# A change to a kernel

A Trainium2 kernel in raw Bass. Each change is traced through the code before it is run; then its result is given, and at the end why.

## The inputs

From the reference program:

~~~python
D_MODEL = 2048
BATCH = 1
SEQ = 256
DEPTH = 1
DEC_BATCH = 8
DEC_SEQ = 4
PAST_LEN = 2048
PAGE_SIZE = 128
N_META = 16
D_CONV = D_MODEL
CONV_W = 3
GLA_HEADS = 4
GLA_DK = D_MODEL // 2 // GLA_HEADS
GLA_DV = D_MODEL // GLA_HEADS
GLA_HK = GLA_HEADS * GLA_DK
GLA_HV = GLA_HEADS * GLA_DV
GATE_RANK = 16
GATE_NORM = 16.0
CHUNK = 64
D_FF = 4 * D_MODEL
ALPHA = (2 * DEPTH) ** 0.25
BETA = (8 * DEPTH) ** -0.25
EPS = 1e-5
SPLITS = (D_CONV, D_CONV, D_CONV, GLA_HK, GLA_HK, GLA_HV, GLA_HV, GATE_RANK, D_MODEL, D_MODEL)
D_IN_PROJ = D_CONV * 3 + GLA_HK * 2 + GLA_HV * 2 + GATE_RANK + D_MODEL * 2
kernel_name = 'gated_conv_gla_hybrid_step'
_drawn_inputs = setup_inputs
def setup_inputs(seed: int = 0) -> dict:
    key = jax.random.key(seed)
    ks = jax.random.split(key, 20)
    f32 = jnp.float32
    n = lambda k, shape, s: jax.random.normal(k, shape, f32) * s
    return {
        'x_prompt': n(ks[0], (BATCH, SEQ, D_MODEL), 1.0),
        'x_sample': n(ks[1], (DEC_BATCH, DEC_SEQ, D_MODEL), 1.0),
        'state_conv': n(ks[2], (DEPTH, DEC_BATCH, CONV_W - 1, D_CONV), 1.0),
        'state_gla': n(ks[3], (DEPTH, DEC_BATCH, GLA_HEADS, GLA_DK, GLA_DV), 1.0),
        'meta': n(ks[4], (N_META, D_MODEL), 1.0),
        'ln_in_w': 1.0 + n(ks[5], (D_MODEL,), 0.02),
        'ln_in_b': n(ks[6], (D_MODEL,), 0.02),
        'w_in': n(ks[7], (DEPTH, D_MODEL, D_IN_PROJ), D_MODEL ** -0.5),
        'conv_w': n(ks[8], (DEPTH, CONV_W, D_CONV), CONV_W ** -0.5),
        'w_a2': n(ks[9], (DEPTH, GATE_RANK, GLA_HK), GATE_RANK ** -0.5),
        'b_a2': n(ks[10], (DEPTH, GLA_HK), 0.1),
        'gn_w': 1.0 + n(ks[11], (DEPTH, GLA_DV), 0.02),
        'w_o': n(ks[12], (DEPTH, D_MODEL, D_MODEL), BETA * D_MODEL ** -0.5),
        'ln1_w': 1.0 + n(ks[13], (DEPTH, D_MODEL), 0.02),
        'ln1_b': n(ks[14], (DEPTH, D_MODEL), 0.02),
        'w1': n(ks[15], (DEPTH, D_MODEL, D_FF), D_MODEL ** -0.5),
        'w2': n(ks[16], (DEPTH, D_FF, D_MODEL), BETA * D_FF ** -0.5),
        'ln2_w': 1.0 + n(ks[17], (DEPTH, D_MODEL), 0.02),
        'ln2_b': n(ks[18], (DEPTH, D_MODEL), 0.02),
    }
def setup_inputs(seed=0):
    import zlib
    import numpy as np
    out = dict(_drawn_inputs(seed))
    spreads = {}
    factors = {'gn_w': 8.0, 'ln1_b': 2.674, 'ln2_w': 2.819, 'ln2_b': 2.841}
    for name, (base, spread) in spreads.items():
        noise = np.random.default_rng([zlib.crc32(name.encode()), seed]).standard_normal(out[name].shape)
        drawn = base * np.exp(spread * noise) if base else spread * noise
        out[name] = __import__('jax').numpy.asarray(drawn.astype(out[name].dtype))
    for name, factor in factors.items():
        out[name] = (out[name] * factor).astype(out[name].dtype)
    return out
~~~

## The kernel

This version passes the check below. Parts that the changes do not touch are left out, as marked.

~~~python
from contextlib import ExitStack
import concourse.bass as bass
from concourse import mybir
F32 = mybir.dt.float32
F32R = mybir.dt.float32r
BF16 = mybir.dt.bfloat16
ALU = mybir.AluOpType
ACT = mybir.ActivationFunctionType
AX_X = mybir.AxisListType.X
P = 128
D = 2048
KT = D // P
META, SEQ = 16, 256
NSEQ, DSEQ = 8, 4
DEC = NSEQ * DSEQ
PROMPT = META + SEQ
T = PROMPT + DEC
N = T - META
HEADS, DK, DV = 4, 256, 512
DT = DK // P
# ... lines 21 to 26 left out
NB = GW // P
UK = 2
UNITS = KT // UK
SLOTS = 4
HG = 8
CHUNK = 128
# ... lines 33 to 41 left out
P_INW, P_INB, P_LW, P_LB, P_BA, P_GN, P_CW = 0, 16, 32, 48, 64, 72, 76
P_ALL = P_CW + CW * KT
# ... lines 44 to 55 left out
GATE_AFTER = {1: range(0, 4), 2: range(4, 6), 3: range(6, 8), 4: range(8, 10), 5: range(10, 12), 6: range(12, KT)}
WA_LO = 32
WA_W = WA_LO + RANK
# ... lines 59 to 69 stand in the diff
    w_in, w_o, w1, w2 = w_in[0], w_o[0], w1[0], w2[0]
    with ExitStack() as ctx:
        scope = [ctx]
        def sb(name, shape, dt=F32):
            return scope[-1].enter_context(nc.sbuf_tensor(name, shape, dt))
        def sem(name):
            return ctx.enter_context(nc.semaphore(name))
# ... lines 77 to 84 left out
        params = sb("params", [P, P_ALL])
# ... lines 86 to 92 left out
        stage = sb("stage", [P, NB, N])
# ... lines 94 to 97 left out
        block_mask = sb("block_mask", [P, 4, BLOCK], BF16)
        segmask = sb("segmask", [P, NSEQ])
        carry = sb("carry", [P, T], BF16)
# ... lines 101 to 108 stand in the diff
                got = alloc()
                scope.pop()
            return got
# ... lines 112 to 115 left out
        xrow, wa1, wa1_parts, a1_low, hf, prow, strow, stats_in, unused, sums = phase(start_buffers)
        def head_buffers():
            return dict(
                lev=sb("lev", [P, 4, DT, T]), eb=sb("eb", [P, DT, T]), kh=sb("kh", [P, DT, T]),
                bT=sb("bT", [P, DT, T]), qh=sb("qh", [P, DT, CHUNK]), prod=sb("prod", [P, 4, CHUNK]),
                ktok=sb("ktok", [P, 2, DT, P]), kst=sb("kst", [P, DT, 96], F32R), vst=sb("vst", [P, NB, 96], F32R),
                V=sb("V", [P, NB, T]), F=sb("F", [P, NB, N]), kt2=sb("kt2", [16, DT, P]),
                kstk=sb("kstk", [96, DT, P]), kms=sb("kms", [96, 2, DT, P], F32R), tmpA=sb("tmpA", [P, CHUNK]),
                onT=sb("onT", [P, NB, N]), QK=sb("QK", [P, NB, T]), A=sb("A", [P, NB, T]), B=sb("B", [P, NB, T]),
                vtok=sb("vtok", [P, 3, DV]), vstk=sb("vstk", [96, DV], F32R), att=sb("att", [P, 3, CHUNK]),
                S=sb("S", [P, DT, DV]), S0=sb("S0", [P, S0_SLOTS, DT, DV]), uD=sb("uD", [P, NB, NSEQ, 6]),
                tails=sb("tails", [P, NB, 18]), ebl=sb("ebl", [P, DT, 11]),
                ss=sb("ss", [P, 3]), rs=sb("rs", [P, 3]), ms=sb("ms", [P, 3]))
        hb = phase(head_buffers)
        lev, eb, kh, bT, qh, prod, ktok, kst, vst = (hb[k] for k in "lev eb kh bT qh prod ktok kst vst".split())
        V, Fs, kt2, kstk, kms, tmpA, onT, QK = (hb[k] for k in "V F kt2 kstk kms tmpA onT QK".split())
        A, B, vtok, vstk, att, S, S0, uD = (hb[k] for k in "A B vtok vstk att S S0 uD".split())
# ... lines 133 to 149 stand in the diff
        x_hi_flat, x_lo_flat = (x[:, :, :].rearrange("p k t -> p (k t)") for x in (x_hi, x_lo))
        ln_hi, ln_lo, ln_parts = x_hi_flat[0:2, 0:D], x_hi_flat[0:2, D:2 * D], x_lo_flat[0:5, 0:D]
        bank = [ctx.enter_context(nc.psum_tensor(f"bank{n}", [P, 512], F32)) for n in range(NB)]
        gbank = [ctx.enter_context(nc.psum_tensor(f"gbank{n}", [P, 512], F32)) for n in range(4)]
# ... lines 154 to 160 left out
        g_full = [sem(f"g_full{n}") for n in range(4)]
        g_free = [sem(f"g_free{n}") for n in range(4)]
# ... lines 163 to 172 left out
        const_ready = sem("const_ready")
# ... lines 174 to 188 left out
        eb_ready = sem("eb_ready")
        kd_ready = sem("kd_ready")
        kdecay_ready = sem("kdecay_ready")
# ... lines 192 to 200 stand in the diff
        ebl_ready = sem("ebl_ready")
        vst_ready = sem("vst_ready")
        kms_ready = sem("kms_ready")
# ... lines 204 to 214 left out
        att_ready = sem("att_ready")
        sc1_ready = sem("sc1_ready")
        s0_landed = [sem(f"s0_landed{s}") for s in range(S0_SLOTS)]
        s0_stored = [sem(f"s0_stored{s}") for s in range(S0_SLOTS)]
# ... lines 219 to 221 left out
        tail_stored = sem("tail_stored")
        fhi_ready = sem("fhi_ready")
        f_ready = sem("f_ready")
# ... lines 225 to 259 left out
        def g_filled(h, k, use):
            return g_index(h, k, use) + 1
# ... lines 262 to 277 left out
        def split_hi(act, g, i, with_k=None):
# ... lines 279 to 289 left out
            nc.scalar.activation(w_hi[:, s, :, :], raw[:, s, :, :], ACT.Copy).then_inc(hi_ready, 1)
        def split_lo(dve, g, i):
            s = i % SLOTS
            dve.wait_ge(hi_ready, UNITS * g + i + 1)
            nc.vector.tensor_tensor(w_lo[:, s, :, :], raw[:, s, :, :], w_hi[:, s, :, :].bitcast(F32),
                                    ALU.subtract).then_inc(lo_ready, 1)
# ... lines 296 to 336 left out
        def row_transposes(pe, first, g, free=None):
# ... lines 338 to 347 left out
        def _(sp):
# ... lines 349 to 372 left out
            for h in range(HEADS):
                for j, first in enumerate([CC, None, WV, CX, CB, WGA, WG, WGB]):
# ... lines 375 to 377 left out
                    for i in range(UNITS):
                        s, rows = i % SLOTS, slice(i * UK * P, (i + 1) * UK * P)
# ... lines 380 to 400 left out
            for s in range(S0_SLOTS):
                sp.wait_ge(s0_stored[s], 1 + 16 * HEADS * len(range(s, NSEQ, S0_SLOTS)))
# ... lines 403 to 405 left out
        def _(pe):
# ... lines 407 to 452 left out
            def level(h, k, c, c0, w, entries, use):
                pe.wait_ge(g_free[k], g_available(h, k, use))
                for m, buf in enumerate(entries):
                    out = gbank[k][0:w, m * w:(m + 1) * w]
                    for d in range(DT):
                        ks = QK[:, DT + d, c0:c0 + w] if buf is None else lev[:, buf, d, c0:c0 + w]
                        qs = QK[:, d, c0:c0 + w] if buf is None else ks
                        last = nc.tensor.matmul(out, ks, qs, start=(d == 0), stop=(d == DT - 1))
                return last
            def block_levels(h, c, entries, use, out):
                pe.wait_ge(g_free[c], g_available(h, c, use))
                for m, buf in enumerate(entries):
                    for d in range(DT):
                        for r in range(0, CHUNK, BLOCK):
                            cols = slice(c * CHUNK + r, c * CHUNK + r + BLOCK)
                            ks = QK[:, DT + d, cols] if buf is None else lev[:, buf, d, cols]
                            qs = QK[:, d, cols] if buf is None else ks
# ... lines 470 to 483 left out
                        .then_inc(g_full[1 + d], 1)
            def seq_read(h, i):
# ... lines 486 to 499 stand in the diff
                for n in range(NB):
                    last = transpose(src[0](n), src[1](n), rows)
                last.then_inc(g_full[k], 1)
            def o_transposed(h, c):
# ... lines 504 to 514 stand in the diff
                    return None
                def after(unit):
                    if unit in READ_AFTER:
                        m = READ_AFTER.index(unit)
                        if m < len(PIECE_SEQS[j]):
                            seq_read(h, PIECE_SEQS[j][m])
                            seq_write(h, PIECE_SEQS[j][m])
# ... lines 522 to 535 left out
            def seq_write(h, i):
                pe.wait_ge(kms_ready, NSEQ * h + i + 1)
                state_update(h, f"d{i}", kms[:, i % 2, :, :], vstk[:, :])
            for h in range(HEADS):
                for j in range(HG):
# ... lines 541 to 552 left out
                    if j == 2:
# ... lines 554 to 558 left out
                        level(h, 2, 2, 2 * CHUNK, 48, [None, 0, 1, 2], "lev_a2").then_inc(g_full[2], 1)
# ... lines 560 to 594 left out
                    if j == 5:
                        pe.wait_ge(att_ready, 3 * h + 3)
# ... lines 597 to 668 left out
        def _(act):
# ... lines 670 to 680 left out
            def normalise_half(i, q):
                c = slice(q * (D // 2), (q + 1) * (D // 2))
                nc.scalar.activation(xrow[:, i, c], xrow[:, i, c], ACT.Identity, bias=nbias[:, i:i + 1],
                                     scale=rstd[:, i:i + 1]).then_inc(rows_ready[i], 1)
# ... lines 685 to 688 left out
            nc.scalar.activation(params[:, :], gbank[0][:, 0:P_ALL], ACT.Copy).then_inc(g_free[0], 1)
            split_hi(act, 0, 0)
            act.wait_ge(g_full[1], 1)
            nc.scalar.activation(stT[:, :, :], gbank[1][:, 0:16 * KT], ACT.Copy).then_inc(g_free[1], 1)
            act.wait_ge(g_free[0], 1)
            for i in range(UNITS):
                for k in (UK * i, UK * i + 1):
# ... lines 696 to 699 left out
                    nc.scalar.activation(hf[:, k % HF_SLOTS, :], gbank[n][:, 0:T], ACT.Identity,
                                         bias=params[:, P_INB + k:P_INB + k + 1],
                                         scale=params[:, P_INW + k:P_INW + k + 1]).then_inc(g_free[n], 1)
# ... lines 703 to 708 left out
                if i == 2:
                    act.wait_ge(wa1_landed, 16)
                    act.wait_ge(const_ready, 1)
                    nc.scalar.activation(wa1_parts[:, :, 0:RANK], wa1[:, :, 0:RANK], ACT.Copy).then_inc(wa1_split, 1)
            act.wait_ge(g_full[3], 1)
            nc.scalar.activation(a1_low[:, :], gbank[3][WA_LO:WA_W, 0:T], ACT.Copy).then_inc(a1_low_ready, 1)
            def evacuate(g, dst, func, scale=1.0):
                for n in range(NB):
                    act.wait_ge(bank_full, banks_full(g, n))
                    nc.scalar.activation(dst(n), bank[n][:, 0:dst(n).shape[-1]], func,
                                         scale=(scale if n < DT else 1.0)).then_inc(bank_free[n], 1)
            def normalise(h, c, k, use, rows, summed=None):
                o = gbank[k] if summed is None else summed
                act.wait_ge(g_full[k], g_filled(h, k, use))
                nc.scalar.activation(junk[0:rows, :], o[0:rows, :], ACT.Square,
                                     accum_out=ss[0:rows, c:c + 1]).then_inc(ss_ready, 1)
                act.wait_ge(rs_ready, 3 * h + c + 1)
                if summed is None:
                    act.wait_ge(g_full[2], g_filled(h, 2, f"s{c}"))
                dst = vtok[0:rows, c, :] if summed is None else o2_low[:, :]
                nc.scalar.activation(dst, o[0:rows, :], ACT.Copy,
                                     scale=rs[0:rows, c:c + 1]).then_inc(g_free[k], 1)
            def rows_back(h, k, use, w, skip, at):
                act.wait_ge(g_full[k], g_filled(h, k, use))
                for n in range(NB):
                    last = nc.scalar.activation(onT[:, n, at:at + w - skip], gbank[k][:, n * w + skip:(n + 1) * w],
                                                ACT.Copy, scale=params[:, P_GN + n:P_GN + n + 1])
                last.then_inc(g_free[k], 1)
# ... lines 737 to 748 stand in the diff
                act.dma_start(gla_sample[0, i, bass.ds(h, 1), :, :].rearrange("o (d p) v -> p (o d) v", p=P),
                              S0[:, s, :, :]).then_inc(s0_stored[s], 16)
            def merged_hi(k):
                act.wait_ge(m_ready, HEADS if k == HEADS - 1 else HEADS - 1)
                nc.scalar.activation(f_hi[:, NB * k:NB * (k + 1), :], mix[:, NB * k:NB * (k + 1), :], ACT.Copy)\
                    .then_inc(fhi_ready, 1)
            def head(h, final=False):
                for j in range(HG):
# ... lines 757 to 764 stand in the diff
                            rows_back(h, 0, "o1T", CHUNK, 0, CHUNK - META)
                        if j == 1 and i > SLOTS:
                            exp_level(h, i - SLOTS - 1)
                        if j == 3 and i < 7:
                            lv = i - SLOTS
                            act.wait_ge(dist_ready, 7 * h + 4 + lv + 1)
                            nc.scalar.activation(lev[:, lv, :, 0:2 * CHUNK], lev[:, lv, :, 0:2 * CHUNK], ACT.Exp,
                                                 scale=1.0 / 16).then_inc(exp_ready, 1)
                    for i in range(SLOTS - 1):
                        split_hi(act, g + 1, i, with_k=(h if j == 0 else None))
                        if j == 7 and i == 1:
                            act.wait_ge(g_full[0], g_filled(h, 0, "tail"))
                            nc.scalar.activation(tailrow, gbank[0][0:18, :], ACT.Copy).then_inc(g_free[0], 1)
                        if final and j == 7 and i == 2:
# ... lines 779 to 785 stand in the diff
                            normalise(h, 2, 3, "o2", 48, o2_sum)
                        if j == 1 and i == 0:
                            exp_level(h, 3)
                        if j == 1 and i == 1:
                            nc.scalar.activation(eb[:, :, :], bT[:, :, :], ACT.Exp, scale=1.0 / 16).then_inc(eb_ready, 1)
                        if j == 1 and i == 2:
                            act.wait_ge(kd_ready, h + 1)
                            nc.scalar.activation(kh[:, :, :], kh[:, :, :], ACT.Exp, scale=1.0 / 16)\
# ... lines 794 to 810 left out
                    if j == 6:
                        for n in range(NB):
                            act.wait_ge(bank_full, banks_full(g, n))
                            nc.scalar.activation(Fs[:, n, :], bank[n][:, 0:N], ACT.Sigmoid)
                            nc.scalar.activation(QK[:, n, 0:N], bank[n][:, 0:N], ACT.Copy).then_inc(bank_free[n], 1)
# ... lines 816 to 821 left out
                    if j == 0:
                        for d in range(DT):
                            act.wait_ge(g_full[d], g_filled(h, d, f"z{d}"))
                            nc.scalar.activation(lev[:, 2, d, :], gbank[d][:, 0:T], ACT.Identity,
                                                 bias=params[:, bass.ds(P_BA + DT * h + d, 1)]).then_inc(g_free[d], 1)
# ... lines 827 to 829 left out
                        nc.scalar.activation(lev[:, 3, :, :], lev[:, 3, :, :], ACT.Exp, scale=-1.0).then_inc(act_step, 1)
# ... lines 831 to 833 left out
                    if j == 2:
                        act.wait_ge(tail_stored, 32 * h + 1)
                        act.wait_ge(g_full[3], g_filled(h, 3, "kT"))
                        nc.scalar.activation(ktok[:, :, :, :], gbank[3][:, :], ACT.Copy).then_inc(g_free[3], 1)
                    if j == 3:
                        for c, w in enumerate([CHUNK, CHUNK, 48]):
                            act.wait_ge(g_full[c], g_filled(h, c, f"v{c}"))
                            nc.scalar.activation(vtok[0:w, c, :], gbank[c][0:w, :], ACT.Copy).then_inc(g_free[c], 1)
                        act.wait_ge(g_full[3], g_filled(h, 3, "vst"))
                        nc.scalar.activation(vstk[:, :], gbank[3][0:96, :], ACT.Copy).then_inc(g_free[3], 1)
                    if j == 4:
                        act.wait_ge(g_full[3], g_filled(h, 3, "kst"))
                        nc.scalar.activation(kstk[:, :, :], gbank[3][0:96, 0:DK], ACT.Copy).then_inc(g_free[3], 1)
                    if j in (5, 6):
                        for i in PIECE_SEQS[j]:
                            store_state(h, i)
                        normalise(h, j - 5, 0, f"o{j - 5}", CHUNK)
                    if j == 7:
                        act.wait_ge(g_free[2], g_emptied(h, 2, "s2"))
                        act.dma_start(gla_prompt[0, 0, bass.ds(h, 1), :, :].rearrange("o (d p) v -> p (o d) v", p=P),
                                      S[:, :, :]).then_inc(S_stored, 16)
                        act.wait_ge(g_free[0], g_emptied(h, 0, "tail"))
# ... lines 856 to 862 stand in the diff
                for i in range(SLOTS - 1):
                    split_hi(act, g + 1, i)
# ... lines 865 to 872 left out
            for j in range(0, NB):
                group_splits(WO_G + j, SLOTS)
                split_hi(act, WO_G + j + 1, SLOTS - 1)
                for n in range(NB):
                    k = NB * j + n
                    act.wait_ge(bank_free[n], bank_frees(WO_G + j))
                    nc.scalar.activation(x_hi[:, k, META:T], stage[:, n, :], ACT.Identity,
                                         scale=params[:, P_LW + k:P_LW + k + 1]).then_inc(rw_hi_ready, 1)
            def affine(i):
                a, e = NORM_STEPS[i]
                act.wait_ge(norm_ready, i + 1)
                for f in range(a, e):
                    last = nc.scalar.activation(mix[:, f, :], mix[:, f, :], ACT.Identity,
                                                bias=params[:, P_LB + f:P_LB + f + 1],
                                                scale=params[:, P_LW + f:P_LW + f + 1])
# ... lines 888 to 893 left out
                nc.scalar.activation(x_hi[:, a:e, META:T], mix[:, a:e, :], ACT.Copy).then_inc(x1hi_ready, 1)
# ... lines 895 to 897 left out
            nc.scalar.activation(pair[:, 1, 0, :], gbank[3][:, 0:N], ACT.Copy).then_inc(mean_copied, 1)
# ... lines 899 to 915 left out
            def relu_group(g):
                for n in range(NB):
                    act.wait_ge(bank_full, banks_full(g, n))
                    nc.scalar.activation(pair[:, 0, n, :], bank[n][:, 0:N], ACT.Relu).then_inc(bank_free[n], 1)
# ... lines 920 to 943 left out
            nc.scalar.activation(nb_cols[:, :], gbank[3][0:5, 0:N], ACT.Copy).then_inc(nb_cols_ready, 1)
        @block.vector
        def _(dve):
# ... lines 947 to 950 left out
            dve.wait_ge(dve_step, 1)
            for c in (0, CHUNK, 2 * CHUNK):
# ... lines 953 to 960 stand in the diff
                    if q == 2:
                        dve.wait_ge(x_half_landed[i], 16)
                    last = nc.vector.bn_stats(stats_in[0:rows, i, q, :], xrow[0:rows, i, q * 512:(q + 1) * 512])
                last.then_inc(dve_step, 1)
                dve.wait_ge(dve_step, 2 * i + 2)
                nc.vector.bn_aggr(mv[0:rows, i, :], stats_in[0:rows, i, :, :].rearrange("p q s -> p (q s)"))\
# ... lines 967 to 971 left out
            def normalise_half(i, rows, q):
                c = slice(q * (D // 2), (q + 1) * (D // 2))
                nc.vector.tensor_scalar(xrow[0:rows, i, c], xrow[0:rows, i, c], neg_mean[0:rows, i:i + 1],
                                        rstd[0:rows, i:i + 1], ALU.add, ALU.mult).then_inc(rows_ready[i], 1)
# ... lines 976 to 980 left out
            for i in range(UNITS):
                for k in (UK * i, UK * i + 1):
# ... lines 983 to 986 left out
                    nc.vector.tensor_tensor(x_lo[:, k, :], hf[:, k % HF_SLOTS, :], x_hi[:, k, :].bitcast(F32),
                                            ALU.subtract).then_inc(x_lo_ready, 1)
                split_lo(dve, 0, i)
                if i == 2:
                    dve.wait_ge(wa1_split, 1)
                    nc.vector.tensor_tensor(wa1_parts[:, :, WA_LO:WA_W], wa1[:, :, 0:RANK],
                                            wa1_parts[:, :, 0:RANK].bitcast(F32), ALU.subtract).then_inc(wa1_split, 1)
            dve.wait_ge(a1_low_ready, 1)
            nc.vector.tensor_tensor(a1T[:, :], gbank[3][0:RANK, 0:T], a1_low[:, :], ALU.add).then_inc(g_free[3], 1)
# ... lines 996 to 998 left out
            def distance(h, lv, L, hi):
# ... lines 1000 to 1002 left out
                nc.vector.tensor_tensor(out, b, ref, ALU.subtract).then_inc(dve_step, 1)
# ... lines 1004 to 1008 left out
            def small_levels(h, k, use, rows, w, msk, sums):
                if k > 0:
                    dve.wait_ge(sc1_ready, 3 * h + k)
                dve.wait_ge(g_full[k], g_filled(h, k, use))
# ... lines 1013 to 1018 left out
            def large_levels(h, c):
                if c > 0:
                    dve.wait_ge(att_ready, 3 * h + c)
                dve.wait_ge(g_full[c], g_filled(h, c, f"lev_b{c}"))
                nc.vector.tensor_tensor(att[:, c, :], gbank[c][:, 0:CHUNK], mask[:, 4, :], ALU.mult).then_inc(g_free[c], 1)
                dve.wait_ge(g_free[c], g_emptied(h, c, f"lev_b{c}"))
                dve.wait_ge(sc1_ready, 3 * h + 3)
                for r in range(0, CHUNK, BLOCK):
# ... lines 1027 to 1036 stand in the diff
                s = i % S0_SLOTS
                for d in range(DT):
                    dve.wait_ge(g_full[1 + d], g_filled(h, 1 + d, f"d{i}"))
                    nc.vector.scalar_tensor_tensor(out=S0[:, s, d, :], in0=S0[:, s, d, :],
                                                   scalar=ebl[:, d, 3 + i:4 + i], in1=gbank[1 + d][:, :],
                                                   op0=ALU.mult, op1=ALU.add).then_inc(g_free[1 + d], 1)
            def prompt_state(h, c):
                for d in range(DT):
                    dve.wait_ge(g_full[1 + d], g_filled(h, 1 + d, f"s{c}"))
                    if c == 0:
                        if d == 0:
                            dve.wait_ge(S_stored, 16 * h + 1)
                        nc.vector.tensor_copy(S[:, d, :], gbank[1 + d][:, :]).then_inc(g_free[1 + d], 1)
# ... lines 1050 to 1060 left out
            def head(h, final=False):
                step = [0]
                def link(ins):
                    ins.then_inc(dve_step, 1)
                    step[0] += 1
                    dve.wait_ge(dve_step, STEP0 + HS * h + step[0])
                for j in range(HG):
# ... lines 1068 to 1075 stand in the diff
                            lv = i - SLOTS
                            distance(h, lv, LEVELS[lv], T)
                            step[0] += 1
                            dve.wait_ge(dve_step, STEP0 + HS * h + step[0])
                            negative(lv, T).then_inc(dist_ready, 1)
                        if j == 3 and i < 7:
                            lv = 4 + i - SLOTS
                            if i == SLOTS:
                                dve.wait_ge(g_full[3], g_filled(h, 3, "kT"))
                            distance(h, lv, LEVELS[lv], 2 * CHUNK)
                            step[0] += 1
                            dve.wait_ge(dve_step, STEP0 + HS * h + step[0])
                            negative(lv - 4, 2 * CHUNK).then_inc(dist_ready, 1)
# ... lines 1089 to 1119 left out
                        if j == 6 and i == SLOTS:
                            dve.wait_ge(bank_free[NB - 1], bank_frees(g - 1))
                            dve.wait_ge(cb_used, h + 1)
                            nc.vector.tensor_tensor(B[:, :, 0:N], B[:, :, 0:N], A[:, :, 0:N], ALU.mult)\
                                .then_inc(ga_used, 1)
                    for i in range(SLOTS):
                        if j == 7 and i == SLOTS - 1:
                            dve.wait_ge(silu_ready, h + 1)
                            dve.wait_ge(bank_free[NB - 1], bank_frees(g))
                            nc.vector.tensor_tensor(QK[:, :, 0:N], QK[:, :, 0:N], A[:, :, 0:N], ALU.mult)\
                                .then_inc(gated_ready, 1)
# ... lines 1131 to 1137 stand in the diff
                                merged_lo(0)
                            prompt_state(h, 2)
                        if j in PIECE_SEQS and UNITS + i in UPDATE_AFTER[:len(PIECE_SEQS[j])]:
                            seq_state(h, PIECE_SEQS[j][UPDATE_AFTER.index(UNITS + i)])
                        if j == 1 and i == 0:
                            b0, k0 = bT[:, :, 0:2 * CHUNK], kh[:, :, 0:2 * CHUNK]
                            v = b0.rearrange("p d (c t) -> p d c t", t=CHUNK)
# ... lines 1145 to 1151 left out
                            nc.vector.tensor_tensor(kh[:, :, PROMPT:T].rearrange("p d (c t) -> p d c t", t=DSEQ),
                                                    v[:, :, :, DSEQ - 1:DSEQ].to_broadcast([P, DT, NSEQ, DSEQ]), v,
                                                    ALU.subtract).then_inc(kd_ready, 1)
# ... lines 1155 to 1163 left out
                    if j == 2:
# ... lines 1165 to 1167 left out
                        small_levels(h, 2, "lev_a2", 48, 48, mask2[0:48, 0:4, :], att[0:48, 2, 0:48])
                    if j == 4:
                        for c in range(2):
                            large_levels(h, c)
# ... lines 1172 to 1179 stand in the diff
                    if j == 7:
                        if final:
                            merged_lo(1)
                        for a, e, of, k in ((0, EARLY, "o1T", 0), (EARLY, N, "o2T", 3)):
# ... lines 1184 to 1203 left out
            def row_stats_of(m, first, last_use=True):
                for t in range(NTT):
                    dve.wait_ge(g_full[t], first(t))
# ... lines 1207 to 1223 left out
            def stage_x(j):
                f = bass.ds(NB * j, NB)
                nc.vector.tensor_tensor(stage[:, :, :], x_hi[:, f, META:T].bitcast(F32), x_lo[:, f, META:T].bitcast(F32),
                                        ALU.add).then_inc(x_staged, 1)
# ... lines 1228 to 1265 left out
            def aggregate():
# ... lines 1267 to 1269 left out
                nc.vector.tensor_scalar(var[0:TT, :], mv[0:TT, :, 1], EPS, None, ALU.add).then_inc(row_stats, 1)
# ... lines 1271 to 1390 left out
            for m, (t, c) in enumerate(PIECES):
                y = yrow[0:TT, t, c]
                dve.wait_ge(shift_full, m + 1)
                nc.vector.scalar_tensor_tensor(out=y, in0=y, scalar=rstd[0:TT, t:t + 1],
                                               in1=shift_bank[m % len(shift_bank)][0:TT, :],
                                               op0=ALU.mult, op1=ALU.add).then_inc(yb_ready, 1)
        @block.gpsimd
        def _(pool):
# ... lines 1399 to 1461 left out
            pool.wait_ge(const_ready, 1)
            pool.wait_ge(g_free[3], 1)
            def load_state(h, i):
                s = i % S0_SLOTS
                per = len(range(s, NSEQ, S0_SLOTS))
                pool.wait_ge(s0_stored[s], 16 * (per * h + i // S0_SLOTS) + 1)
                pool.dma_start(S0[:, s, :, :], state_gla[0, i, bass.ds(h, 1), :, :]
                               .rearrange("o (d p) v -> p (o d) v", p=P)).then_inc(s0_landed[s], 16)
            def select_keys(h, i):
                if i >= 2:
                    pool.wait_ge(g_full[2], g_filled(h, 2, f"d{i - 2}"))
# ... lines 1473 to 1483 left out
            for h in range(HEADS):
# ... lines 1485 to 1491 left out
                nc.gpsimd.tensor_copy(ebl[:, :, 2:11], eb[:, :, PROMPT - 1:T:DSEQ]).then_inc(ebl_ready, 1)
                pool.wait_ge(bank_free[NB - 1], bank_frees(HG * h + 1))
                def decay(lv, hi):
                    L = LEVELS[lv]
                    pool.wait_ge(exp_ready, 7 * h + lv + 1)
                    for d in range(DT):
                        x = lev[:, lv % 4, d, 0:hi].rearrange("p (b l) -> p b l", l=2 * L)
                        q = QK[:, d, 0:hi].rearrange("p (b l) -> p b l", l=2 * L)
                        k = QK[:, DT + d, 0:hi].rearrange("p (b l) -> p b l", l=2 * L)
# ... lines 1501 to 1504 left out
                    decay(lv, T)
                pool.wait_ge(kdecay_ready, h + 1)
# ... lines 1507 to 1535 stand in the diff
                alone(pool)
                nc.gpsimd.tensor_copy(kst[:, :, 0:DEC], kh[:, :, PROMPT:T])
                nc.gpsimd.tensor_copy(kst[:, :, 2 * DEC:3 * DEC], kh[:, :, PROMPT:T]).then_inc(pool_head, 1)
                pool.wait_ge(pool_head, h + 1)
                nc.gpsimd.tensor_tensor(kst[:, :, DEC:2 * DEC], kh[:, :, PROMPT:T], kst[:, :, 0:DEC].bitcast(F32),
                                        ALU.subtract).then_inc(qk_pool, 1)
                pool.wait_ge(bank_free[NB - 1], bank_frees(HG * h + 2))
                alone(pool)
                nc.gpsimd.tensor_copy(vst[:, :, 0:DEC], V[:, :, PROMPT:T]).then_inc(vst_ready, 1)
                nc.gpsimd.tensor_copy(vst[:, :, DEC:2 * DEC], V[:, :, PROMPT:T]).then_inc(vst_ready, 1)
                pool.wait_ge(vst_ready, 3 * h + 2)
                nc.gpsimd.tensor_tensor(vst[:, :, 2 * DEC:3 * DEC], V[:, :, PROMPT:T], vst[:, :, 0:DEC].bitcast(F32),
                                        ALU.subtract).then_inc(vst_ready, 1)
# ... lines 1549 to 1586 left out
            for s in range(S0_SLOTS):
                pool.wait_ge(s0_stored[s], 1 + 16 * HEADS * len(range(s, NSEQ, S0_SLOTS)))
# ... lines 1589 to 1624 left out
            for at, row in enumerate((ln_hi[0:1, :], ln_hi[0:1, :], ln_lo[0:1, :], ln_hi[1:2, :], ln_lo[1:2, :])):
                pool.dma_start(ln_parts[at:at + 1, :], row).then_inc(ln_parts_landed, 16)
# ... lines 1627 to 1646 left out
~~~

## The check

Each version is built for the chip and then run in the instruction-level simulator with its race detector on. The run must end, and the outputs must be finite and agree with the reference within bounds. A version can fail by a data race, a semaphore race, a deadlock, NaN or inf, wrong values, a read of memory that it has not written, or a refusal by the build. The simulator fills memory that was never written with NaN and refuses most reads of bytes that still belong to an earlier tile.

## Change 1, to the kernel above

~~~diff
--- before.py
+++ after.py
@@ -59,11 +59,9 @@
 S0_SLOTS = 3
 WARM_FIRST, WARM_NEXT = 48, 6
 PIECE_SEQS = {5: [0, 1, 2], 6: [3, 4, 5], 7: [6, 7]}
-SPLIT_AFTER = [SLOTS, SLOTS + 1, SLOTS + 3]
 READ_AFTER = [SLOTS - 1, SLOTS, SLOTS + 2]
 UPDATE_AFTER = [SLOTS + 3, UNITS, UNITS + 2]
-Q_LO = 64
-QW = Q_LO + 48
+O2_W = DEC + META
 def build(nc, x_prompt, x_sample, state_conv, state_gla, meta, ln_in_w, ln_in_b, w_in, conv_w,
           w_a2, b_a2, gn_w, w_o, ln1_w, ln1_b, w1, w2, ln2_w, ln2_b,
           y_prompt, y_sample, conv_prompt, gla_prompt, conv_sample, gla_sample):
@@ -101,8 +99,10 @@
         a1T = sb("a1T", [RANK, T])
         wa2h = sb("wa2h", [RANK, DK])
         stT = sb("stT", [P, KT, NSEQ * 2])
-        q_dec = sb("q_dec", [P, (DT - 1) * 48 + QW])
-        q_parts = sb("q_parts", [P, DT, NSEQ, QW], F32R)
+        q_dec = sb("q_dec", [P, DT, O2_W])
+        q_seq = sb("q_seq", [P, DT, NSEQ, DEC])
+        sb("spacing", [P, 320])
+        o2_low, o2_sum = sb("o2_low", [O2_W, DV]), sb("o2_sum", [O2_W, DV])
         def phase(alloc):
             with ExitStack() as inner:
                 scope.append(inner)
@@ -133,17 +133,11 @@
         tails, ebl, ss, rs, ms = (hb[k] for k in "tails ebl ss rs ms".split())
         junk = prod[:, :, :].rearrange("p a b -> p (a b)")
         tailrow = ktok[0:18, :, :, :].rearrange("p a b c -> p (a b c)")
-        def state_parts():
-            return sb("s_hi", [P, 2, DT, DV], F32R), sb("s_lo", [P, 2, DT, DV], F32R)
-        def o2_parts():
-            return sb("o2_low", [48, DV]), sb("o2_sum", [48, DV])
         def tail_buffers():
             return (sb("f_hi", [P, KT, N], F32R), sb("f_lo", [P, KT, N], F32R),
                     sb("pair", [P, 2, NB, N]), sb("diag", [P, 2, NTT, TT]), sb("yrow", [P, NTT, D]),
                     sb("ln_w_row", [P, D]), sb("ln_rows", [2, D]), sb("nb_parts", [P, NTT, 5], F32R),
                     sb("nb_cols", [5, N], F32R), sb("wb_cols", [P, NB, 2]))
-        s_hi, s_lo = phase(state_parts)
-        o2_low, o2_sum = phase(o2_parts)
         scope.pop()
         consts.close()
         f_hi, f_lo, pair, diag, yrow, ln_w_row, ln_rows, nb_parts, nb_cols, wb_cols = phase(tail_buffers)
@@ -192,9 +186,6 @@
         lev_ready = sem("lev_ready")
         wa2h_landed = sem("wa2h_landed")
         q_step = sem("q_step")
-        s_hi_ready = sem("s_hi_ready")
-        s_lo_ready = sem("s_lo_ready")
-        s_read = sem("s_read")
         o2_low_ready = sem("o2_low_ready")
         o2_sum_ready = sem("o2_sum_ready")
         qk_pool = sem("qk_pool")
@@ -486,14 +477,13 @@
                 if i == 0:
                     pe.wait_ge(g_free[3], g_available(h, 3, "o2"))
                     alone(pe)
-                pe.wait_ge(s_lo_ready, NSEQ * h + i + 1)
+                s = i % S0_SLOTS
+                pe.wait_ge(s0_landed[s], 16 * (len(range(s, NSEQ, S0_SLOTS)) * h + i // S0_SLOTS + 1))
                 for d in range(DT):
-                    nc.tensor.matmul(gbank[3][0:QW, :], q_parts[:, d, i, :], s_hi[:, i % 2, d, :],
-                                     start=(i == 0 and d == 0), stop=False)
-                for d in range(DT):
-                    last = nc.tensor.matmul(gbank[3][0:48, :], q_parts[:, d, i, 0:48], s_lo[:, i % 2, d, :],
-                                            start=False, stop=False)
-                last.then_inc(s_read, 1)
+                    for n in range(NB):
+                        nc.tensor.matmul(gbank[3][DEC * n:DEC * (n + 1), 0:P], q_seq[:, d, i, :],
+                                         S0[:, s, d, n * P:(n + 1) * P], start=(i == 0 and d == 0),
+                                         stop=(i == NSEQ - 1 and d == DT - 1))
             def rows_to_features(h, k, use, src, rows):
                 pe.wait_ge(g_free[k], g_available(h, k, use))
                 alone(pe)
@@ -504,11 +494,16 @@
                 rows_to_features(h, 0, f"o{c}T", (lambda n: gbank[0][:, n * P:(n + 1) * P],
                                                   lambda n: vtok[:, c, n * P:(n + 1) * P]), P)
             def last_chunk(h):
-                nc.tensor.matmul(gbank[3][0:48, :], att[0:48, 2, 0:48], vtok[0:48, 2, :], start=False, stop=False)
+                half = DV // 2
+                def out(q):
+                    return gbank[3][64 * q:64 * q + O2_W, P:P + half]
+                for q in range(2):
+                    nc.tensor.matmul(out(q), att[0:48, 2, 64:64 + O2_W], vtok[0:48, 2, q * half:(q + 1) * half],
+                                     start=True, stop=False)
                 for d in range(DT):
-                    w = QW if d == DT - 1 else 48
-                    last = nc.tensor.matmul(gbank[3][0:w, :], q_dec[:, d * 48:d * 48 + w], S[:, d, :],
-                                            start=False, stop=(d == DT - 1))
+                    for q in range(2):
+                        last = nc.tensor.matmul(out(q), q_dec[:, d, :], S[:, d, q * half:(q + 1) * half],
+                                                start=False, stop=(d == DT - 1))
                 last.then_inc(g_full[3], 1)
             def sequences(h, j):
                 if j not in PIECE_SEQS:
@@ -737,12 +732,6 @@
             def exp_level(h, lv):
                 act.wait_ge(dist_ready, 7 * h + lv + 1)
                 nc.scalar.activation(lev[:, lv, :, :], lev[:, lv, :, :], ACT.Exp, scale=1.0 / 16).then_inc(exp_ready, 1)
-            def state_hi(h, i):
-                s = i % S0_SLOTS
-                act.wait_ge(s0_landed[s], 16 * (len(range(s, NSEQ, S0_SLOTS)) * h + i // S0_SLOTS + 1))
-                if i >= 2:
-                    act.wait_ge(s_read, NSEQ * h + i - 1)
-                nc.scalar.activation(s_hi[:, i % 2, :, :], S0[:, s, :, :], ACT.Copy).then_inc(s_hi_ready, 1)
             def store_state(h, i):
                 s = i % S0_SLOTS
                 act.wait_ge(g_free[2], g_emptied(h, 2, f"d{i}"))
@@ -757,8 +746,6 @@
                     g = HG * h + j
                     for i in range(UNITS if g == 0 else SLOTS, UNITS):
                         split_hi(act, g, i, with_k=(h if j == 1 else None))
-                        if j in PIECE_SEQS and i in SPLIT_AFTER[:len(PIECE_SEQS[j])]:
-                            state_hi(h, PIECE_SEQS[j][SPLIT_AFTER.index(i)])
                         if j == 7 and i == SLOTS + 1:
                             rows_back(h, 0, "o0T", CHUNK, META, 0)
                         if j == 7 and i == SLOTS + 3:
@@ -779,7 +766,13 @@
                             merged_hi(0)
                         if j == 7 and i == 1:
                             act.wait_ge(g_full[3], g_filled(h, 3, "o2"))
-                            nc.scalar.activation(o2_low[:, :], gbank[3][Q_LO:QW, :], ACT.Copy).then_inc(o2_low_ready, 1)
+                            for n in range(NB):
+                                nc.scalar.activation(o2_low[0:DEC, n * P:(n + 1) * P],
+                                                     gbank[3][DEC * n:DEC * (n + 1), 0:P], ACT.Copy)
+                            for q in range(2):
+                                last = nc.scalar.activation(o2_sum[:, q * DV // 2:(q + 1) * DV // 2],
+                                                            gbank[3][64 * q:64 * q + O2_W, P:P + DV // 2], ACT.Copy)
+                            last.then_inc(o2_low_ready, 1)
                             for seq in PIECE_SEQS[j]:
                                 store_state(h, seq)
                             act.wait_ge(o2_sum_ready, h + 1)
@@ -856,7 +849,13 @@
                         act.dma_start(conv_prompt[0, 0, :, bass.ds(h * GW, GW)], tailrow[0:2]).then_inc(tail_stored, 16)
                         act.dma_start(conv_sample[0].rearrange("i c d -> (i c) d")[:, bass.ds(h * GW, GW)],
                                       tailrow[2:18]).then_inc(tail_stored, 16)
-                        rows_back(h, 3, "o2T", 48, 0, 2 * CHUNK - META)
+                        act.wait_ge(g_full[3], g_filled(h, 3, "o2T"))
+                        for n in range(NB):
+                            gain = params[:, P_GN + n:P_GN + n + 1]
+                            rows = gbank[3][:, n * O2_W:(n + 1) * O2_W]
+                            nc.scalar.activation(onT[:, n, SEQ:N], rows[:, 0:DEC], ACT.Copy, scale=gain)
+                            last = nc.scalar.activation(onT[:, n, SEQ - META:SEQ], rows[:, DEC:O2_W], ACT.Copy, scale=gain)
+                        last.then_inc(g_free[3], 1)
             def group_splits(g, first):
                 for i in range(first, UNITS):
                     split_hi(act, g, i)
@@ -953,8 +952,8 @@
                 nc.vector.memset(carry[:, c:c + 1], 0.0)
             nc.vector.memset(carry[:, PROMPT:T:DSEQ], 0.0)
             nc.vector.memset(wa1_parts[:, :, :].bitcast(F32), 0.0)
-            nc.vector.memset(q_parts[:, :, :, :].bitcast(F32), 0.0)
-            nc.vector.memset(q_dec[:, :], 0.0).then_inc(const_ready, 1)
+            nc.vector.memset(q_seq[:, :, :, :], 0.0)
+            nc.vector.memset(q_dec[:, :, :], 0.0).then_inc(const_ready, 1)
             for i, rows in enumerate([P, P]):
                 dve.wait_ge(x_landed[i], 16 if i == 1 else 32)
                 for q in range(4):
@@ -1027,10 +1026,6 @@
                     a = att[r:r + BLOCK, c, r:r + BLOCK]
                     last = nc.vector.tensor_tensor(a, a, block_sums(c)[r:r + BLOCK, :], ALU.add)
                 last.then_inc(att_ready, 1)
-            def state_lo(h, i):
-                dve.wait_ge(s_hi_ready, NSEQ * h + i + 1)
-                nc.vector.tensor_tensor(s_lo[:, i % 2, :, :], S0[:, i % S0_SLOTS, :, :],
-                                        s_hi[:, i % 2, :, :].bitcast(F32), ALU.subtract).then_inc(s_lo_ready, 1)
             def seq_state(h, i):
                 if i == 0:
                     dve.wait_ge(ebl_ready, h + 1)
@@ -1068,8 +1063,6 @@
                     g = HG * h + j
                     for i in range(UNITS if g == 0 else SLOTS, UNITS):
                         split_lo(dve, g, i)
-                        if j in PIECE_SEQS and i in SPLIT_AFTER[:len(PIECE_SEQS[j])]:
-                            state_lo(h, PIECE_SEQS[j][SPLIT_AFTER.index(i)])
                         if j in PIECE_SEQS and i == UPDATE_AFTER[0]:
                             seq_state(h, PIECE_SEQS[j][0])
                         if j == 1:
@@ -1131,7 +1124,7 @@
                         split_lo(dve, g + 1, i)
                         if j == 7 and i == 1:
                             dve.wait_ge(o2_low_ready, h + 1)
-                            nc.vector.tensor_tensor(o2_sum[:, :], gbank[3][0:48, :], o2_low[:, :], ALU.add)\
+                            nc.vector.tensor_tensor(o2_sum[0:DEC, :], o2_sum[0:DEC, :], o2_low[0:DEC, :], ALU.add)\
                                 .then_inc(o2_sum_ready, 1)
                         if j == 7 and i == 2:
                             if final:
@@ -1172,8 +1165,10 @@
                         dve.wait_ge(g_full[2], g_filled(h, 2, "lev_b2"))
                         dve.wait_ge(att_ready, 3 * h + 2)
                         link(nc.vector.tensor_tensor(tmpA[0:48, 0:48], gbank[2][0:48, 0:48], mask2[0:48, 4, :], ALU.mult))
-                        nc.vector.tensor_tensor(att[0:48, 2, 0:48], att[0:48, 2, 0:48], tmpA[0:48, 0:48], ALU.add)\
-                            .then_inc(att_ready, 1)
+                        for at, a, e in ((64, META, 48), (64 + DEC, 0, META)):
+                            last = nc.vector.tensor_tensor(att[0:48, 2, at:at + e - a], att[0:48, 2, a:e],
+                                                           tmpA[0:48, a:e], ALU.add)
+                        last.then_inc(att_ready, 1)
                         nc.vector.tensor_copy(kt2[:, :, :], gbank[2][0:16, P:P + DK]).then_inc(g_free[2], 1)
                     if j in (5, 6):
                         prompt_state(h, j - 5)
@@ -1507,29 +1502,21 @@
                 nc.gpsimd.tensor_tensor(kh[:, :, :], kh[:, :, :], QK[:, DT:2 * DT, :], ALU.mult).then_inc(qk_pool, 1)
                 nc.gpsimd.tensor_tensor(qh[:, :, :], QK[:, 0:DT, CHUNK:2 * CHUNK], eb[:, :, CHUNK:2 * CHUNK], ALU.mult)\
                     .then_inc(qk_pool, 1)
-                nc.gpsimd.tensor_tensor(q_dec[:, 0:DT * 48].rearrange("p (d c) -> p d c", c=48)[:, :, 0:META],
+                nc.gpsimd.tensor_tensor(q_dec[:, :, DEC:O2_W],
                                         QK[:, 0:DT, 2 * CHUNK:PROMPT],
                                         eb[:, :, 2 * CHUNK:PROMPT], ALU.mult).then_inc(qk_pool, 1)
                 q = tmpA[:, 0:DT * DEC].rearrange("p (d t) -> p d t", t=DEC)
                 nc.gpsimd.tensor_tensor(q, QK[:, 0:DT, PROMPT:T], eb[:, :, PROMPT:T], ALU.mult).then_inc(q_step, 1)
-                pool.wait_ge(q_step, 2 * h + 1)
+                pool.wait_ge(q_step, h + 1)
                 alone(pool)
                 m = NSEQ - 1
-                def columns(d, at):
-                    flat, step = q_parts[:, d, :, :].rearrange("p a b -> p (a b)"), QW + DSEQ
-                    first, end = at + META, at + META + m * step
-                    return (flat[:, first:end].rearrange("p (i c) -> p i c", c=step)[:, :, 0:DSEQ],
-                            flat[:, end:end + DSEQ].rearrange("p (i c) -> p i c", c=DSEQ))
-                pieces = []
                 for d in range(DT):
+                    flat, step = q_seq[:, d, :, :].rearrange("p a b -> p (a b)"), DEC + DSEQ
                     qs = q[:, d, :].rearrange("p (i c) -> p i c", c=DSEQ)
-                    pieces += zip((qs[:, 0:m, :], qs[:, m:NSEQ, :]), columns(d, 0), columns(d, Q_LO))
-                for x, hi, lo in pieces:
-                    last = nc.gpsimd.tensor_copy(hi, x)
-                last.then_inc(q_step, 1)
-                pool.wait_ge(q_step, 2 * h + 2)
-                for x, hi, lo in pieces:
-                    last = nc.gpsimd.tensor_tensor(lo, x, hi.bitcast(F32), ALU.subtract)
+                    nc.gpsimd.tensor_copy(flat[:, 0:m * step].rearrange("p (i c) -> p i c", c=step)[:, :, 0:DSEQ],
+                                          qs[:, 0:m, :])
+                    last = nc.gpsimd.tensor_copy(flat[:, m * step:m * step + DSEQ].rearrange("p (i c) -> p i c", c=DSEQ),
+                                                 qs[:, m:NSEQ, :])
                 last.then_inc(qk_pool, 1)
                 decay(3, T)
                 pool.wait_ge(qk_pool, 5 * h + 1)
~~~

### Trace

1. Hunks in order.
 - Constants: `Q_LO`, `QW`, `SPLIT_AFTER` go; `O2_W` = 32+16 = 48.
 - Buffers: `q_dec` becomes [P,2,48], and `q_seq` [P,2,8,32] replaces `q_parts`. `spacing` is added, and `o2_low`/`o2_sum` move to the outer scope. The `s_hi`/`s_lo` phase and three semaphores go.
 - PE: `seq_read` reads `S0` directly into `gbank[3]` columns 0:128. `last_chunk` writes columns 128:384.
 - ACT: `state_hi` goes, a six-copy evacuation of `gbank[3]` appears, and the `o2T` evacuation is reordered.
 - DVE: memsets, `state_lo` goes, `o2_sum` is added in SBUF, and `att` is written at columns 64:112.
 - Pool: `q_dec` and `q_seq` writes, and `q_step` counts.

2. Space. The old block was `q_dec` (48+112)·4 = 640 B plus `q_parts` 2·8·112·4 = 7168 B, 7808 B in all. The new one is 384 + 2048 + 1280 (`spacing`) + 2048 + 2048 = 7808 B. Every later base address stays where it was.

3. Pool layout of `q_seq`. `step` = 36. Sequence i sits at flat 36i = 32i+4i: row i, columns 4i..4i+3. i=0 gives 0, i=3 gives 108, and i=7 gives 252:256, the end of 256 elements. The first copy covers 0:252 in seven groups. Other columns keep the DVE memset, behind `const_ready`, which Pool waits for. Output row 4i+t is thus the decode token, and the other sequences add zero.

4. Pool counts. `q_step` now rises once per head, and the wait is `h + 1`: 1, 2, 3, 4. `qk_pool` rises for `kh`, `qh`, `q_dec`, `q_seq` and `kst`, five per head, so `5*h+1` keeps its meaning. The `q` in `tmpA` is read only after its own completion wait, which the Trainium skill (GPSIMD reference) requires between cores. Overwriting `q_seq` for head h+1 follows `bank_frees(HG*(h+1)+1)`. That needs PE's group of the next head, issued after head h's last `seq_read`; matmuls complete in program order.

5. Who orders `S0`? The removed ACT wait on `s0_landed` reappears in PE: slot 0 values for h=0 are 16 (i=0), 32 (i=3), 48 (i=6), with three loads per head; slot 2 has two (i=2, 5). `seq_state` on DVE overwrites `S0` after `g_full[1+d]` for `d{i}`. Those increments come from `seq_write`, issued after `seq_read(h,i)` in `after`, so both the landing and PE's reads precede the overwrite. The store waits `g_free[2]`, and the next load waits `s0_stored`. Only one load per slot is in flight, so the count is not ambiguous.

6. Could PE now deadlock waiting for a load? Sequence 6 uses slot 0 and needs the store of sequence 3, which ACT issues at the end of j=6 after DVE's updates. Sequence 5 is read after unit 6 of j=6 and updated at `UNITS+2`. Nothing in that chain needs PE's j=7 read at unit 3. Removed waits (`s_read`, `s_hi_ready`, `s_lo_ready`) protected the removed buffers; the landing of `S0` that they also passed on is now waited for by PE. Pool's hidden interleaving of loads and key selection is unchanged.

7. PSUM bits in `gbank[3]`. For i=0, d=0 each n starts its own quadrant: partitions 0:32, 32:64, 64:96, 96:128. By the Trainium skill's PSUM page a start clears the bank only on quadrants written, so n=1 does not disturb n=0. For d=1 and i=1..7 all bits in columns 0:128 are set and sums accumulate.

8. `last_chunk` starts again, over quadrants 0-1 for q=0 and 2-3 for q=1, clearing bits for columns 0:128 too. Would a later `seq_read` overwrite? Its call site is left out, but its `g_full[3]` increment is the one ACT takes as complete for "o2", and the earlier version closed the whole group there, so it follows i=7. Clearing leaves data intact. The following d=0,1 matmuls touch 128:384, whose bits the start matmuls set. q=0 and q=1 share no quadrant.

9. Operand shapes. `att[0:48,2,64:112]` gives M=48, K=48; the right side is 48×256. `q_dec[:, d, :]` gives M=48, K=128. Outputs begin at 0 or 64, and the reads' outputs at multiples of 32 with M=32, 128 columns. Both operands of each are F32, and `block_levels` already multiplies F32 into 32-row pieces. Each output stays in one bank.

10. `att` columns. `att` has 128 columns, and inputs lie in 0:48, disjoint. The sources carry `link` and the `att_ready` wait. The final increment is on the later of two FIFO instructions. Key rows keep their old order, matching `vtok` rows; only query columns permute. `q_dec` puts the 16 tokens at 32:48, the same permutation, with decode columns zero.

11. ACT evacuation. `o2_low[0:32, 128n:128n+128]` comes from partitions 32n. `o2_sum[:, 256q:256q+256]` comes from partitions 64q, columns 128:384. That is every column of both buffers' used rows. DVE adds only rows 0:32; rows 32:48 of `o2_low` are not read there. `o2_sum_ready` then orders ACT's `normalise`, which fills all 48 rows of `o2_low` before the transpose. `g_free[3]` is raised after all PSUM reads. The next head's write to `o2_low` follows ACT's wait on "o2T".

12. Reordered `o2T`. Columns 0:32 go to `onT` 256:288, and 32:48 go to 240:256. Both are right.

13. Overlay in the last head. `consts.close()` lets `f_hi` cover the outer constants, perhaps including `o2_low`, while PE still transposes it. `merged_hi(0)` at i=2 writes only `f_hi` 0:4, 4·288·4 = 4608 B. `o2_low` starts 384+2048+1280 = 3712 B after `q_dec`, and `a1T`, `wa2h`, `stT` put 1216+1024+1024 = 3264 B before it, giving at least 6976 if they lie in the same scope. `f_lo` begins at 18432; the constants would need over 10624 B ahead of `q_dec` to reach it. The scope's opening line is left out, so this stays a residual risk. The `f_hi` write over `q_dec`/`q_seq` follows ACT's "o2" wait, hence PE's reads.

14. Precision rises if anything: whole fp32 operands replace the hi/lo pieces. No fault is established. The riskiest access is `o2_low` in the outer scope against `f_hi` and `f_lo`, closed as far as printed by the 4608-byte extent; next is the second start in `gbank[3]`, closed because it clears bits and not data after the reads. The forecast is a pass.

Verdict before the run: it passes the check (chance of passing: 81 in 100).

### Result

The version passed the check.

## Why change 1 passed

A near version failed with a data race:

~~~text
RaceCondition: Single-core race (core 0)
WRITE(f_lo) without proper synchronization with prior op READ(ktok) that updates tail_stored to 113, but this WRITE only waited on tail_stored >= 97. The prior op is SDMA packets on HWDGE queue of Activation (qActDynamicHW) engines 0,1 (#43 on engine 0).
Prior Instruction I-19194 : ACT DMACopy wait:S[g_free0]>=43 out=[dt.float32@out_2_set+1536:[[2048, 2], [1, 512]]] in=[dt.float32@ktok_set:[[512, 2], [1, 512]]] queue=qActDynamicHW mode=Copy oob_is_err=True cce_op=AluOpType.bypass single_packet=False ant_dge_precooked=True  update:S[tail_stored]+=16
[cut]
~~~

From that version to this one:

~~~diff
--- before.py
+++ after.py
@@ -102,4 +102,6 @@
         q_dec = sb("q_dec", [P, DT, O2_W])
         q_seq = sb("q_seq", [P, DT, NSEQ, DEC])
+        sb("spacing", [P, 320])
+        o2_low, o2_sum = sb("o2_low", [O2_W, DV]), sb("o2_sum", [O2_W, DV])
         def phase(alloc):
             with ExitStack() as inner:
@@ -124,11 +126,10 @@
                 S=sb("S", [P, DT, DV]), S0=sb("S0", [P, S0_SLOTS, DT, DV]), uD=sb("uD", [P, NB, NSEQ, 6]),
                 tails=sb("tails", [P, NB, 18]), ebl=sb("ebl", [P, DT, 11]),
-                ss=sb("ss", [P, 3]), rs=sb("rs", [P, 3]), ms=sb("ms", [P, 3]),
-                o2_low=sb("o2_low", [O2_W, DV]), o2_sum=sb("o2_sum", [O2_W, DV]))
+                ss=sb("ss", [P, 3]), rs=sb("rs", [P, 3]), ms=sb("ms", [P, 3]))
         hb = phase(head_buffers)
         lev, eb, kh, bT, qh, prod, ktok, kst, vst = (hb[k] for k in "lev eb kh bT qh prod ktok kst vst".split())
         V, Fs, kt2, kstk, kms, tmpA, onT, QK = (hb[k] for k in "V F kt2 kstk kms tmpA onT QK".split())
         A, B, vtok, vstk, att, S, S0, uD = (hb[k] for k in "A B vtok vstk att S S0 uD".split())
-        tails, ebl, ss, rs, ms, o2_low, o2_sum = (hb[k] for k in "tails ebl ss rs ms o2_low o2_sum".split())
+        tails, ebl, ss, rs, ms = (hb[k] for k in "tails ebl ss rs ms".split())
         junk = prod[:, :, :].rearrange("p a b -> p (a b)")
         tailrow = ktok[0:18, :, :, :].rearrange("p a b c -> p (a b c)")
~~~

The easiest place to break is the SBUF overlay. After `consts.close()`, the tail buffers `f_hi` and `f_lo` reuse bytes of the constants and head buffers while the last head still runs.

The removed `q_dec` and `q_parts` took 640 + 7168 = 7808 B per partition. The new block takes 384 + 2048 + 1280 + 2048 + 2048 = 7808 B. `sb("spacing", [P, 320])` and the outer-scope `o2_low`, `o2_sum` therefore leave every head buffer, `ktok` among them, at its old address, while `f_lo` keeps its place too.

The near version lacked those 1280 + 4096 = 5376 B ahead of the head buffers, so `ktok` sat that much lower. Its message names WRITE(f_lo) against the ACT DMA that reads `ktok` and raises `tail_stored` to 113. The write had waited only for 97 = 32·3 + 1, and 113 is the first tail store of head 3. Likely an early `merged_lo` slice of `f_lo` then covered `ktok`; the message does not name the slice, and the body of `merged_lo` and the full base are not printed. No line of this diff adds a wait for that store; what differs between the two versions is the placement.

The deciding rule comes from the message: a compute engine's write over reused bytes must be ordered after the DMA that still reads them. That `o2_low` itself stays clear of early `f_hi` writes is shown only by the simulator pass.

The trace in hindsight. The forecast was right. Step 2 decided it: 7808 B before and after, so later bases stay put. The trace never named `ktok` or its tail stores, the pair of the near failure, although step 2 covers it. Step 13 looked for harm only to `o2_low`, `q_dec` and `q_seq`, and took `merged_hi(0)` alone; the printed `merged_lo(1)` suggests a second `f_hi` slice, from 4608 to 9216 B, whose place against `o2_low` stays unprinted. Steps 6, 8, 9 and 13 leaned on left-out lines: Pool's interleaving, the call site of `last_chunk`, the value of `BLOCK`, and the scope's opening. The result settles those doubts for the simulator; no chip run is shown.

To carry over. When a change shrinks or moves buffers ahead of a region that later buffers overlay, recompute which early slices of the new tenant land on which old buffer, and check that each such write is ordered after the old buffer's last reader, DMA stores included.
